# A change to a kernel

A Trainium2 kernel in raw Bass. Each change is traced through the code before it is run; then its result is given, and at the end why.

## The inputs

From the reference program:

~~~python
D_MODEL = 1024
BATCH = 1
SEQ = 1024
DEPTH = 1
BRANCH_WIDTH = D_MODEL // 2
N_BRANCH = 3
HG_HEADS = 4
HG_HEAD_DIM = BRANCH_WIDTH // HG_HEADS
HG_CHUNK = 16
S5_GROUP_CH = 16
S5_GROUPS = BRANCH_WIDTH // S5_GROUP_CH
S5_STATE = 64
RG_BLOCKS = 4
RG_BLOCK_W = BRANCH_WIDTH // RG_BLOCKS
RG_CONV = 4
RG_C = 8.0
IN_COLS = 4 * BRANCH_WIDTH + BRANCH_WIDTH + 2 * BRANCH_WIDTH + N_BRANCH * D_MODEL
N_EXPERTS = 64
N_EXPERT_GROUPS = 8
TOPK_GROUPS = 4
TOP_K = 8
EXPERT_HIDDEN = D_MODEL // 4
ROUTED_SCALE = 2.5
MOE_BLOCK = 128
DN_ALPHA = (2 * DEPTH) ** 0.25
DN_BETA = (8 * DEPTH) ** -0.25
LN_EPS = 1e-5
RMS_EPS = 1e-6
kernel_name = 'hybrid_hgrn2_s5_rglru_moe_deepnorm'
~~~

The reference program's inputs, by name, type and shape:

~~~text
x: float32 [1, 1024, 1024]
w_in: float32 [1, 1024, 6656]
b_gate: float32 [1, 3072]
hgrn_lb_logits: float32 [1, 512]
hgrn_norm_w: float32 [1, 512]
s5_a_re: float32 [1, 32, 64]
s5_a_im: float32 [1, 32, 64]
s5_b_re: float32 [1, 32, 64, 16]
s5_b_im: float32 [1, 32, 64, 16]
s5_c_re: float32 [1, 32, 16, 64]
s5_c_im: float32 [1, 32, 16, 64]
s5_d: float32 [1, 512]
s5_log_dt: float32 [1, 32]
s5_glu_w: float32 [1, 512, 512]
s5_glu_b: float32 [1, 512]
rg_conv_w: float32 [1, 4, 512]
rg_conv_b: float32 [1, 512]
rg_wa: float32 [1, 4, 128, 128]
rg_ba: float32 [1, 512]
rg_wx: float32 [1, 4, 128, 128]
rg_bx: float32 [1, 512]
rg_lambda: float32 [1, 512]
w_branch: float32 [1, 3, 512, 1024]
w_out: float32 [1, 1024, 1024]
ln1_g: float32 [1, 1024]
ln1_b: float32 [1, 1024]
router_w: float32 [1, 1024, 64]
router_bias: float32 [1, 64]
exp_w1: float32 [1, 64, 1024, 256]
exp_w3: float32 [1, 64, 1024, 256]
exp_w2: float32 [1, 64, 256, 1024]
sh_w1: float32 [1, 1024, 256]
sh_w3: float32 [1, 1024, 256]
sh_w2: float32 [1, 256, 1024]
ln2_g: float32 [1, 1024]
ln2_b: float32 [1, 1024]
~~~

## The kernel

This version passes the check below. Parts that the changes do not touch are left out, as marked.

~~~python
from contextlib import ExitStack
import numpy as np
import concourse.bass as bass
from concourse import mybir
F32 = mybir.dt.float32
BF16 = mybir.dt.bfloat16
I32 = mybir.dt.int32
F32R = mybir.dt.float32r
ALU = mybir.AluOpType
ACT = mybir.ActivationFunctionType
AX = mybir.AxisListType.X
P = 128
D = 1024
T = 1024
KD = D // P
W = 512
WT = W // P
HALF = 512
C = 128
NCH = T // C
LEVELS = [1, 2, 4, 8, 16, 32, 64]
G, NS, CH = 32, 64, 16
GP = G // 2
HP = GP // 2
SC = 8
NM = T // SC
E, TOPK, NG = 64, 8, 8
EH = 256
NH = KD * 2 * EH
NW = NH + 2 * D
SHB = T // P
BODY, LASTB, OVR = 6, 5, 32
BIGB = 9
NOV = 4 * BIGB
STEPS = 22 * BODY
OVC = SHB + STEPS
NBT = OVC + BIGB + 1
TRASH = P
PLACED = (LASTB - 2, LASTB - 1)
ACT_MOMENTS = (1, 3, 5)
EROW = 1152
RS = EROW // 32
DEFROW = E * RS
NROW = T + TRASH
SC0 = (16 * 4, 16 * 4)
assert SC0 == (SHB // 2 * 16,) * 2
ALPHA = 2.0 ** 0.25
LN_EPS, RMS_EPS = 1e-5, 1e-6
BIG = 1e30
PI = float(np.pi)
PI_IN = float(np.nextafter(np.float32(np.pi), np.float32(0)))
TP1 = 6.28125
TP2 = float(np.array(int(np.float32(2 * np.pi - TP1).view(np.int32)) & ~0xFFF, np.int32).view(np.float32))
TP3 = float(np.float32(2 * np.pi - TP1 - TP2))
CV = {}
_o = 0
for _n, _k in (("lb", 4), ("nw", 4), ("glub", 4), ("convw", 16), ("convb", 4), ("ba", 4), ("bx", 4), ("lam", 4), ("bgate", 24)):
    CV[_n] = _o
    _o += _k
NCV = _o
RV = {"ln1g": 0, "ln1b": D, "ln2g": 2 * D, "ln2b": 3 * D, "rb": 4 * D}
NRV = 4 * D + E
(DT, TH, RE, SN, CS, ARE, AIM, NR, NI, QR, QI, DEN, T0, T1, CR, CI, U2R, U2I, U4R, U4I) = range(20)
RJ, UR, UI, PR, PIM, PRR, PIR = 20, 29, 38, 47, 56, 65, 73
NPT = 81
# ... lines 66 to 71 stand in the diff
NWT = W_GA + KD
B_GB, B_GA = KD, 2 * KD
NBR = 3 * KD
def head_tile(i, name):
    return i * HEADW + "fqgv".index(name) if name in "fqgv" else (i * HEADW + 4 if i < WT - 1 else W_LAST) + int(name)
def weight_source(n):
    if n < W_LAST:
        i, r = divmod(n, HEADW)
        return (T_F, T_Q, T_G, T_V)[r] + i + 1 if r < 4 else T_GATE + 2 * KD + 2 * i + r - 4
    if n < W_GB:
        return T_GATE + 2 * KD + 2 * (WT - 1) + n - W_LAST
    return T_GATE + KD + n - W_GB if n < W_GA else T_GATE + n - W_GA
def weight_used(n):
    if n < W_LAST:
        i, r = divmod(n, HEADW)
        return ((1, 0), (3, 0), (1, 1), (3, 1), (1, 2), (1, 3))[r][0], i * 4 + U_HL + (0, 0, 1, 1, 2, 3)[r] + 1
    if n < W_GB:
        return 1, (WT - 1) * 4 + U_HL + n - W_LAST + 1
    return 1, (U_GB + n - W_GB if n < W_GA else U_GA + n - W_GA) + 1
def branch_source(m):
    return 2 * KD + m if m < B_GB else KD + m - B_GB if m < B_GA else m - B_GA
def branch_used(m):
    if m < B_GB:
        i, r = divmod(m, 2)
        return i * 4 + U_HL + (2 if i < WT - 1 else 0) + r + 1
    return (U_GB + m - B_GB if m < B_GA else U_GA + m - B_GA) + 1
ONE = 1
class Chain:
    def __init__(self, eng, sem):
        self.eng, self.sem, self.base, self.n = eng, sem, 0, 0
    def add(self, ins):
        self.n += 1
        ins.then_inc(self.sem, 1)
    def wait(self):
        self.eng.wait_ge(self.sem, self.base + self.n)
    def link(self, ins):
        self.add(ins)
        self.wait()
    def enter(self, i, per, first=0):
        self.start, self.per = self.base + self.n - first * per, per
        self.base, self.n = i * per + self.start, 0
    def leave(self, count):
        assert self.n == self.per, (self.n, self.per)
        self.base, self.n = self.start + self.per * count, 0
def build(nc, a, out, dbg=None):
    ctx = ExitStack()
    with ctx:
        def sem(name):
            return ctx.enter_context(nc.semaphore(name))
        def sbx(stack, name, shape, dt=F32):
            return stack.enter_context(nc.sbuf_tensor(name, shape, dt))
        def sb(name, shape, dt=F32):
            return sbx(ctx, name, shape, dt)
        ps = [ctx.enter_context(nc.psum_tensor(f"ps{i}", [P, HALF], F32)) for i in range(8)]
        PB4 = ps[4:8]
        x1d = nc.dram_tensor("x1_rows", [NROW, D], F32, kind="Internal").ap()
        both = nc.dram_tensor("ffn_rows", [2 * NROW, D], F32, kind="Internal").ap()
        accd = both.rearrange("(r a) d -> a r d", a=2)
        tabd = nc.dram_tensor("places_table", [E * EROW + P, 2], F32, kind="Internal").ap()
        yBd = nc.dram_tensor("yB_kept", [P, WT, T], F32, kind="Internal").ap()
        mixd = nc.dram_tensor("mix_kept", [P, KD, T], F32, kind="Internal").ap()
        ident = sb("ident", [P, P])
        ones = sb("ones", [P, P])
        avg = sb("avg", [P, P])
        mask = sb("mask", [P, len(LEVELS), C // 2], BF16)
        diag = sb("diag", [P, C], BF16)
        ones_b = sb("ones_b", [P, P], BF16)
        before = sb("before", [P, P], BF16)
        chan = sb("chan", [P, NCV])
        sp4 = sb("sp4", [P, WT, 8])
        lb1 = sb("lb1", [P, 2, WT])
        eps = sb("eps", [P, 2])
        lay_a = ExitStack()
        ring = sbx(lay_a, "ring", [P, 6, KD, P])
        zeros = ring[:, 5].rearrange("p k c -> p (k c)")
        bring = sbx(lay_a, "bring", [P, 2, WT, P])
        xT = sbx(lay_a, "xT", [P, KD, T])
        u_tok = sbx(lay_a, "u_tok", [P, G, SC, CH])
        yC = sbx(lay_a, "yC", [P, WT, T])
        N4 = sbx(lay_a, "N4", [P, 4, T])
# ... lines 152 to 357 left out
        k_full = [sem(f"bank_full{i}") for i in range(4)]
# ... lines 359 to 482 left out
        def tail_sp(sp):
            sp.wait_ge(k_full[1], U_GA + KD)
            sp.dma_start(ln1[:], a["ln1"]).then_inc(s_ln1, 16)
            sp.wait_ge(k_full[3], U_GA + KD)
            sp.dma_start(rwt[:], a["router_w"]).then_inc(s_ln1, 16)
            sp.dma_start(rb[:], a["rb"]).then_inc(s_ln1, 16)
            def weights(o, slot, part):
                src = a["experts"][o] if isinstance(o, int) else a["experts"][bass.ds(o, 1)].rearrange("o p n -> (o p) n")
                for cols in ((W2,) if part else H13):
                    sp.dma_start(wraw[slot][:, cols], src[:, cols]).then_inc((w_h, w_o)[part][slot], 16)
# ... lines 493 to 584 left out
        def tail_pool(pool, ch):
# ... lines 586 to 594 left out
            pool.wait_ge(k_full[1], U_GA + KD)
            pool.wait_ge(k_full[3], U_GA + KD)
# ... lines 597 to 697 left out
        def tail_pe(pe):
            mm, tr = nc.tensor.matmul, nc.tensor.transpose
            def project_out(t, h):
# ... lines 701 to 711 left out
                ins.then_inc(k_full[b], 1)
# ... lines 713 to 760 left out
            def product(o, left, slot, c0, first, last):
                for n, (x, w) in enumerate(((1, whi), (1, wlo), (0, whi))):
                    ins = mm(o, left(x), w[slot][:, c0:c0 + HALF], start=first and n == 0, stop=last and n == 2)
                return ins
            def hidden(c, k, o, slot):
# ... lines 766 to 769 left out
                for q in range(KD):
# ... lines 771 to 774 left out
                    ins = product(ps[2 + k][:], lambda x: xgT[:, k, x, q, :], slot, q * 2 * EH, q == 0, q == KD - 1)
# ... lines 776 to 783 left out
            def output(c, o, slot):
# ... lines 785 to 788 left out
                for h in range(2):
                    pe.wait_ge(e_y[h], c + ONE)
                    for q in range(2):
                        ins = product(ps[6 + h][:], lambda x: hTs[:, x, q, :], slot, NH + q * D + h * HALF, q == 0, q == 1)
# ... lines 793 to 802 left out
            def overflow_hidden(i, j):
                slot = slot_of(j)
                pe.wait_ge(w_h[slot], fills(i, j) * 32)
# ... lines 806 to 808 left out
                for q in range(0, KD, 2):
                    for t, rows in tiles():
                        k, c0 = q + t % 2, t // 2 * EH
                        ins = mm(ps[5][rows, 0:EH], xoT[:, k, (j - 2) * OVR:(j - 1) * OVR],
                                 wraw[slot][:, k * 2 * EH + c0:k * 2 * EH + c0 + EH], start=q == 0, stop=q == KD - 2)
# ... lines 814 to 820 left out
            def overflow_output(i, j):
                slot = slot_of(j)
                pe.wait_ge(e_hTe, i * BODY + (j + SHB + ONE))
                pe.wait_ge(e_hTl, i * BODY + (j + SHB + ONE))
                pe.wait_ge(w_o[slot], fills(i, j) * 16)
                pe.wait_ge(e_oh, i * 4 + (j - 1 + ONE))
                pe.wait_ge(e_oy, i * 4 + (j - 2 + ONE))
                for q in range(2):
                    for t, rows in tiles():
                        c0 = NH + q * D + t * (D // 4)
                        ins = mm(ps[4][rows, EH:2 * EH], hto[:, q], wraw[slot][:, c0:c0 + D // 4], start=q == 0, stop=q == 1)
# ... lines 832 to 950 left out
        def tail_act(act, ch):
# ... lines 952 to 954 left out
            def mix_high(t):
                act.wait_ge(g_mix, 6 * KD - 1 + t // 4 + ONE)
                if t >= 2:
                    act.wait_ge(k_full[2 * (t % 2) + 1], U_WO + t // 2)
# ... lines 959 to 986 left out
            def split13(slot, fill, n):
                if n == 0:
                    act.wait_ge(w_h[slot], fill * 32)
                A(whi[slot][:, H13[n]], wraw[slot][:, H13[n]], ACT.Copy).then_inc(e_hih, 1)
            def split2(slot, fill):
                act.wait_ge(w_o[slot], fill * 16)
                A(whi[slot][:, W2], wraw[slot][:, W2], ACT.Copy).then_inc(e_hio, 1)
# ... lines 994 to 1158 left out
        def tail_dve(dve, ch):
# ... lines 1160 to 1173 left out
            def normalised(t, between):
# ... lines 1175 to 1180 left out
                for h in range(2):
                    b = 2 * (t % 2) + h
                    dve.wait_ge(k_full[b], U_WO + t // 2 + 1)
# ... lines 1184 to 1336 left out
            def low(slot, cols, done):
                tt(wlo[slot][:, cols], wraw[slot][:, cols], whi[slot][:, cols].bitcast(F32), ALU.subtract).then_inc(done, 1)
            def split13(o, slot, n):
                dve.wait_ge(e_hih, o * 2 + (n + 1))
                low(slot, H13[n], e_loh)
# ... lines 1342 to 1348 left out
            def split2(o, slot):
                dve.wait_ge(e_hio, o + 1)
                low(slot, W2, e_loo)
# ... lines 1352 to 1400 left out
            def nothing():
                pass
# ... lines 1403 to 1549 left out
        def _(sp):
            def load_w(slot, tile, bank, n):
                if n is not None:
                    sp.wait_ge(k_full[bank], n)
                src = a["w_in"][tile] if isinstance(tile, int) else a["w_in"][bass.ds(tile, 1)].rearrange("o p k c -> (o p) k c")
                sp.dma_start(ring[:, slot], src).then_inc(w_full[slot], 16)
            def load_b(slot, tile, n):
                if n is not None:
                    sp.wait_ge(k_full[3], n)
                src = a["w_branch"][tile] if isinstance(tile, int) else a["w_branch"][bass.ds(tile, 1)].rearrange("o p k c -> (o p) k c")
                sp.dma_start(bring[:, slot], src).then_inc(b_full[slot], 16)
            def next_weight(n):
                if n < NWT:
                    sp.wait_ge(k_full[weight_used(n - 4)[0]], weight_used(n - 4)[1])
                    load_w(n % 4, weight_source(n), None, None)
            def next_branch(m):
                if m < NBR:
                    sp.wait_ge(k_full[3], branch_used(m - 2))
# ... lines 1568 to 1585 left out
            for half in range(2):
# ... lines 1587 to 1589 left out
                if half == 0:
# ... lines 1591 to 1593 left out
                    for s, t in enumerate((T_F, T_Q, T_G, T_V)):
                        load_w(s, t, 2 * (s % 2) + 1, U_RG + s // 2 + 1)
            for s in range(4):
                load_w(s, weight_source(s), 2 * (s % 2) + 1, U_H0 + s // 2 + 1)
# ... lines 1598 to 1615 left out
                            next_branch(t + 2)
                        if t == KD - 1 and h == 1:
                            sp.dma_start(yB, yBd).then_inc(s_yBs, 16)
                    elif step == "X3":
                        next_branch(B_GB + 2)
                    elif step == "KV" and last:
                        sp.wait_ge(h_S, WT)
                        sp.wait_ge(h_kG, WT * 7 + ONE)
                        sp.wait_ge(s_mixs, 16 * 2 * KD)
                        sp.dma_start(mixT[:, 0:4], mixd[:, 0:4]).then_inc(s_mixl[0], 16)
                    elif step == "O" and last:
                        sp.wait_ge(h_pe, i * 5 + 4 + ONE)
                        sp.dma_start(mixT[:, 4:KD - 1], mixd[:, 4:KD - 1]).then_inc(s_mixl[1], 16)
                    elif step == "R" and last:
                        sp.wait_ge(h_o, WT + ONE)
                        sp.dma_start(mixT[:, KD - 1:KD], mixd[:, KD - 1:KD]).then_inc(s_mixl[2], 16)
            for i in range(WT):
                head(i, SCHED[i], i == WT - 1)
            for w0, b0 in ((W_GB, B_GB), (W_GA, B_GA)):
                for j in range(w0 == W_GB, KD):
                    next_weight(w0 + j + 4)
                    next_branch(b0 + j + 2)
                if w0 == W_GB:
                    sp.dma_start(wout[:], a["w_out"]).then_inc(s_wo, 16)
                    sp.wait_ge(s_z, 1)
                    sp.dma_start(x1d[T:NROW, :], zeros).then_inc(s_zd, 16)
            tail_sp(sp)
        @block.gpsimd
        def _(pool):
            ch = Chain(pool, s_pool)
            pool.sem_inc(h_kG, ONE)
            g = nc.gpsimd
            ch.add(g.memset(ident[:], 0.0))
            ch.add(g.memset(before[:], 1.0))
            ch.add(g.memset(ones[:], 1.0))
            ch.add(g.memset(avg[:], 1.0 / P))
            ch.add(g.memset(mask[:], 1.0))
            ch.add(g.memset(eps[:, 0:1], LN_EPS))
            ch.add(g.memset(eps[:, 1:2], RMS_EPS))
            ch.link(g.memset(Tg, 0.0))
            ch.add(g.affine_select(out=ident[:], in_=ident[:], compare_op=ALU.not_equal, fill=1.0, base=0,
                                   pattern=[[-1, P]], channel_multiplier=1))
            ch.add(g.affine_select(out=before[:], in_=before[:], compare_op=ALU.is_gt, fill=0.0, base=0,
                                   pattern=[[1, P]], channel_multiplier=-1))
            for n, h in enumerate(LEVELS):
                m = mask[:, n].rearrange("p (b j) -> p b j", j=h)
                nb = C // (2 * h)
                ch.wait()
                ch.link(g.affine_select(out=m, in_=m, compare_op=ALU.is_ge, fill=0.0, base=0,
                                        pattern=[[-2 * h, nb], [0, h]], channel_multiplier=1))
                ch.add(g.affine_select(out=m, in_=m, compare_op=ALU.is_ge, fill=0.0, base=h - 1,
                                       pattern=[[2 * h, nb], [0, h]], channel_multiplier=-1))
            ch.wait()
            ch.add(g.tensor_copy(ones_b[:], ones[:]))
            g.tensor_copy(diag[:], ident[:]).then_inc(s_const, 1)
            def head(i):
                pool.wait_ge(h_kG, i * 7 + ONE)
                ch.link(g.memset(Gd[:], 1.0))
                for n, h in enumerate(LEVELS):
                    Gv, Fv = (x[:, :].rearrange("p (b j) -> p b j", j=2 * h) for x in (Gd, Fd))
                    nb = T // (2 * h)
                    pool.wait_ge(h_F, i * 7 + (n + 1))
                    g.tensor_tensor(Gv[:, :, 0:h], Gv[:, :, 0:h], Fv[:, :, 2 * h - 1:2 * h].broadcast_to([P, nb, h]),
                                    ALU.mult).then_inc(h_G, 1)
                    pool.wait_ge(h_G, i * 7 + (n + 1))
                    pool.wait_ge(h_lvl, i * 8 + (n + 2))
                    if 0 < n < len(LEVELS) - 1:
                        kv, Gw, Kw = (x[:, :].rearrange("p (b j) -> p b j", j=4 * h)[:, :, 0:2 * h] for x in (kk, Gd, kG))
                        g.tensor_tensor(Kw, kv, Gw, ALU.mult).then_inc(h_kG, 1)
                    else:
                        g.tensor_tensor(kG[:], kk[:], Gd[:], ALU.mult).then_inc(h_kG, 1)
                    pool.wait_ge(h_kG, i * 7 + (n + 1) + ONE)
            pool.wait_ge(s_yB, WT)
            for i in range(WT):
                head(i)
            tail_pool(pool, ch)
        @block.tensor
        def _(pe):
            mm, tr = nc.tensor.matmul, nc.tensor.transpose
            for one in (h_pe, e_hT, e_Y, e_oS, e_oY):
                pe.sem_inc(one, ONE)
            def claim(b, n):
                pe.wait_ge(k_free[b], n)
            def project(slot, nw, h, b, n):
                if h == 0:
                    pe.wait_ge(w_full[slot], nw)
# ... lines 1702 to 1708 stand in the diff
                    for t in range(2):
                        if k == 0:
                            pe.wait_ge(w_full[t], 16)
                        for h in range(2):
                            ins = mm(ps[2 * t + h][:], ring[:, t, k, :], xT[:, k, h * HALF:(h + 1) * HALF], start=k == 0, stop=k == KD - 1)
                            if k == KD - 1:
                                ins.then_inc(k_full[2 * t + h], 1)
            for t in range(2, 4):
                for h in range(2):
                    project((2, 5)[t - 2], 16, h, 2 * (t % 2) + h, U_RX + t // 2)
            pe.wait_ge(s_const, 1)
            rgw = ring[:, 4].rearrange("p (a j) c -> p a j c", a=2)
            def rg_gates(j):
                pe.wait_ge(s_conv, j + 1)
                if j:
                    pe.wait_ge(s_rgact, 2 * j)
                else:
                    pe.wait_ge(w_full[4], 16)
                for m in range(2):
                    for h in range(2):
                        ins = mm(ps[4 + 2 * m + h][:], rgw[:, m, j, :], xcs[j][:, h * HALF:(h + 1) * HALF], start=True, stop=True)
                ins.then_inc(s_rgmm, 1)
            for q in range(4):
                pe.wait_ge(w_full[q], 32 if q < 3 else 16)
            for j in range(WT):
                rg_gates(j)
                for s in (2 * j, 2 * j + 1):
                    claim(s % 4, U_SU + s // 4)
                    for k in range(KD):
                        ins = mm(ps[s % 4][:], xT[:, k, s::SC], ring[:, 0:4, k, :], start=k == 0, stop=k == KD - 1)
                    ins.then_inc(k_full[s % 4], 1)
            def by_rows(q):
                return PB4[2 * (q % 2) + q // 8][:, (q // 2 % 4) * P:(q // 2 % 4 + 1) * P]
            def s5_half(half):
                lo = 2 * HP * half
                if half:
                    pe.wait_ge(s_y5, 1)
                else:
                    pe.wait_ge(s_rgact, 2 * WT)
                    for q in range(4):
                        pe.wait_ge(k_free[q], U_SU + 2)
                for q in range(2 * HP):
                    ins = tr(PB4[q // 4][:, (q % 4) * P:(q % 4 + 1) * P], u_tok[:, lo + q].rearrange("p s c -> p (s c)"), ident[:])
                ins.then_inc(s_pe5, 1)
                yield
                pe.wait_ge(s_ev5, 3 * half + 1)
                pe.wait_ge(s_tab, half + 1)
                for part, src in ((0, InR), (1, InI)):
                    for q in range(HP):
                        ins = tr(PB4[2 * part + q // 4][:, (q % 4) * P:(q % 4 + 1) * P], src[:, q].rearrange("p s c -> p (s c)"), ident[:])
                ins.then_inc(s_pe5, 1)
                yield
                pe.wait_ge(s_ev5, 3 * half + 2)
                pe.wait_ge(s_tab, 2 * half + 1)
                for q in range(2 * HP):
                    r = slice(NS * (q % 2), NS * (q % 2) + NS)
                    o = by_rows(q)[0:CH]
                    mm(o, Bb[r, 0, HP * half + q // 2, :], OutR[r, q // 2, 0:SC, :], start=True, stop=False)
                    ins = mm(o, Bb[r, 1, HP * half + q // 2, :], OutI[r, q // 2, 0:SC, :], start=False, stop=True)
                ins.then_inc(s_pe5, 1)
                yield
                pe.wait_ge(s_ev5, 3 * half + 3)
                for part in range(2):
                    for q in range(2 * HP):
                        o = PB4[2 * part + q // 8][NS * (q % 2):NS * (q % 2) + NS, (q // 2 % 4) * P:(q // 2 % 4 + 1) * P]
                        ins = mm(o, InT[:, part, q // 2, NS * (q % 2):NS * (q % 2) + NS], uT[:, q, :], start=True, stop=True)
                ins.then_inc(s_pe5, 1)
                yield
                pe.wait_ge(s_H, half + 1)
                pe.wait_ge(s_toep, 16 * SC * (half + 1))
                for q in range(2 * HP):
                    r = slice(NS * (q % 2), NS * (q % 2) + NS)
                    o = by_rows(q)
                    mm(o, uT[:, q, :], Tg[:, q, :], start=True, stop=False)
                    mm(o, Hs[r, 0, q // 2, :], OutR[r, q // 2, 1:SC + 1, :], start=False, stop=False)
                    ins = mm(o, Hs[r, 1, q // 2, :], OutI[r, q // 2, 1:SC + 1, :], start=False, stop=True)
                ins.then_inc(s_pe5, 1)
                yield
# ... lines 1787 to 1800 stand in the diff
                if cj >= 2:
                    pe.wait_ge(s_ev5, 6 + cj - 1)
                else:
                    pe.wait_ge(s_y5, 2)
# ... lines 1805 to 1817 stand in the diff
            for e in range(WT):
                if e >= 2:
                    pe.wait_ge(s_glua, e - 1)
                for h in range(2):
                    for k in range(WT):
                        ins = mm(PB4[2 * (e % 2) + h][:], glu[:, k, e * P:(e + 1) * P], yT[:, k, h * HALF:(h + 1) * HALF],
                                 start=k == 0, stop=k == WT - 1)
                ins.then_inc(s_pe5, 1)
            def three(o, w, x, first, last):
                for n, (p, q) in enumerate(((1, 1), (1, 0), (0, 1))):
                    ins = mm(o, w[p], x[q], start=first and n == 0, stop=last and n == 2)
                return ins
            def x_product(w, h, b, n):
                if h == 0:
                    pe.wait_ge(s_wlo, w + 1)
                claim(b, n)
                cols = slice(h * HALF, (h + 1) * HALF)
                for k in range(KD):
                    ins = three(ps[b][:], (ringr[:, w % 4, k, :], rhi[:, w % 2, k, :]), (xl[:, k, cols], xh[:, k, cols]), k == 0, k == KD - 1)
                ins.then_inc(k_full[b], 1)
            def branch(m, h, y, n):
                if h == 0:
                    pe.wait_ge(s_blo, m + 1)
                claim(2 + h, n)
                cols = slice(h * HALF, (h + 1) * HALF)
                for k in range(WT):
                    ins = three(ps[2 + h][:], (bringr[:, m % 2, k, :], bhi[:, m % 2, k, :]), (y[0][:, k, cols], y[1][:, k, cols]),
                                k == 0, k == WT - 1)
                ins.then_inc(k_full[2 + h], 1)
            def head(i, sched, last):
                for step in sched:
                    if step[0] in "wbyPR":
                        continue
                    if step == "V":
                        pe.wait_ge(k_free[3], i * 4 + (U_HL - 2))
                        pe.wait_ge(h_ev, i * 4 + ONE)
                        for n in range(NCH):
                            ins = tr(ps[4 + n // 4][:, (n % 4) * P:(n % 4 + 1) * P], vN[:, n * P:(n + 1) * P], ident[:])
                        ins.then_inc(h_pe, 1)
                    elif step[0] == "L":
                        l = int(step[1])
                        if l == 0:
                            pe.wait_ge(h_ev, i * 4 + 1 + ONE)
                            pe.wait_ge(h_k, i + 1)
                            pe.wait_ge(h_q, i + 1)
                            for n in range(NCH):
                                ins = mm(ps[4 + n // 4][:, (n % 4) * P:(n % 4 + 1) * P], kk[:, n * P:(n + 1) * P], qs[:, n * P:(n + 1) * P],
                                         start=True, stop=True)
                        else:
                            pe.wait_ge(h_lfree, i * 8 + max(1, l - 1))
                            pe.wait_ge(h_qF, i * 8 + l + ONE)
                            if l > 1:
                                pe.wait_ge(h_kG, i * 7 + (l - 1) + ONE)
                            left = kk if l == 1 else kG
                            qc = qF[:, ((l - 1) % 2) * HALF:((l - 1) % 2 + 1) * HALF]
                            for n in range(NCH):
                                ins = mm(ps[4 + l % 2][:, n * 64:(n + 1) * 64], left[:, n * P:(n + 1) * P], qc[:, n * 64:(n + 1) * 64],
                                         start=True, stop=True)
                        ins.then_inc(h_lvl, 1)
                    elif step == "KT":
                        pe.wait_ge(h_lfree, i * 8 + 8)
                        pe.wait_ge(h_kG, i * 7 + 7 + ONE)
                        for n in range(NCH):
                            ins = tr(ps[4 + n // 4][:, (n % 4) * P:(n % 4 + 1) * P], kG[:, n * P:(n + 1) * P], ident[:])
                        ins.then_inc(h_pe, 1)
                    elif step == "KV":
                        pe.wait_ge(h_ev, i * 4 + 2 + ONE)
                        for n in range(NCH - 1):
                            ins = mm(ps[4 + n // 4][:, (n % 4) * P:(n % 4 + 1) * P], kGt[:, n, :], vtok[:, n, :], start=True, stop=True)
                        ins.then_inc(h_pe, 1)
                    elif step == "O":
                        pe.wait_ge(h_S, i + 1)
                        pe.wait_ge(h_qF, i * 8 + 8 + ONE)
                        pe.wait_ge(h_o, i + ONE)
                        for n in range(NCH):
                            o = ps[6 + n // 4][:, (n % 4) * P:(n % 4 + 1) * P]
                            ins = mm(o, vtok[:, n, :], St[:, n * P:(n + 1) * P], start=True, stop=n == 0)
                            if n:
                                ins = mm(o, Sall[:, n, :], qF[:, n * P:(n + 1) * P], start=False, stop=True)
                        ins.then_inc(h_pe, 1)
# ... lines 1898 to 1933 left out
        def _(act):
# ... lines 1935 to 1938 left out
            def evac(out, b, n, func=ACT.Copy, own=None, **kw):
                act.wait_ge(k_full[b], n + 1)
# ... lines 1941 to 1971 left out
            for j in range(WT):
                rg_gates(j)
                for s in (2 * j, 2 * j + 1):
                    act.wait_ge(k_full[s % 4], U_SU + s // 4 + 1)
                    A(u_tok[:, :, s, :], ps[s % 4][:].rearrange("p (g c) -> p g c", g=G), ACT.Copy).then_inc(k_free[s % 4], 1)
            def s5_half(half):
# ... lines 1978 to 1982 left out
                yield
# ... lines 1984 to 1987 left out
                yield
# ... lines 1989 to 1993 left out
                yield
# ... lines 1995 to 2003 left out
            def gate_and_head_evacs():
                for s in range(WT):
                    act.wait_ge(s_conv, s + 1)
                    for h in range(2):
                        yield evac(rgx[:, s, h * HALF:(h + 1) * HALF], 2 * (s % 2) + h, U_RG + s // 2, ACT.Gelu_apprx_tanh)
                act.wait_ge(s_rgy, WT)
                for s in range(4):
                    for h in range(2):
                        yield head_evac(s, h, 2 * (s % 2) + h, U_H0 + s // 2, None)
            evacs = gate_and_head_evacs()
            for half in range(2):
                for n, step in enumerate(s5_half(half)):
                    for _ in range((PB_FIRST, PB_SECOND)[half][n]):
                        next(evacs)
# ... lines 2018 to 2021 left out
                for n in (3, 4):
                    for _ in range((PB_FIRST, PB_SECOND)[half][n]):
                        next(evacs)
# ... lines 2025 to 2032 left out
            next(evacs)
            y_turned(0)
            y_turned(1)
            next(evacs)
            y_turned(2)
            y_turned(3)
            next(evacs)
            def x_high(k):
                A(xh[:, k], xT[:, k], ACT.Copy).then_inc(s_xh, 1)
            def w_high(n):
                act.wait_ge(w_full[n % 4], (64 if n % 4 < 3 else 48) + 16 * (n // 4 + 1))
                if n >= 2:
                    act.wait_ge(k_full[weight_used(n - 2)[0]], weight_used(n - 2)[1])
                flat = lambda x: x.rearrange("p k c -> p (k c)")
                A(flat(rhi[:, n % 2]), flat(ring[:, n % 4]), ACT.Copy).then_inc(s_whi, 1)
            def b_high(m):
                act.wait_ge(b_full[m % 2], 16 * (m // 2 + 1))
                if m >= 2:
                    act.wait_ge(k_full[3], branch_used(m - 2))
# ... lines 2052 to 2056 left out
            def silus(i):
                q, g = (U_H0 + 1, U_H0 + 2) if i == 0 else (i * 4 + U_HL - 3, i * 4 + U_HL - 2)
# ... lines 2059 to 2127 left out
            for m, (br, w0, b0, u) in enumerate(((1, W_GB, B_GB, U_GB), (0, W_GA, B_GA, U_GA))):
                if m:
                    act.wait_ge(k_full[3], U_GB + KD)
# ... lines 2131 to 2142 left out
        def _(dve):
# ... lines 2144 to 2294 left out
            def conv(j):
                dve.wait_ge(k_free[2 * (j % 2) + 1], U_RX + j // 2 + 1)
                dve.wait_ge(k_free[2 * (j % 2)], U_RX + j // 2 + 1)
                if j == 2:
                    dve.wait_ge(k_full[3], U_RX + 2)
# ... lines 2300 to 2326 left out
            def rg_gated(j):
                for h in range(2):
                    dve.wait_ge(k_free[2 * (j % 2) + h], U_RG + j // 2 + 1)
# ... lines 2330 to 2389 left out
            def mixin(h, n, j, before, first):
                dve.wait_ge(g_mix, before * 2 + ONE)
                dve.wait_ge(k_full[2 + h], n + 1)
# ... lines 2393 to 2403 left out
            def decays(i):
                f = U_H0 + 1 if i == 0 else i * 4 + U_HL - 3
# ... lines 2406 to 2436 left out
            def head(i, sched, last):
                K = i * 8
                for step in sched:
# ... lines 2440 to 2485 left out
                    elif step == "R":
                        dve.wait_ge(h_ev, i * 4 + 4 + ONE)
                        L(V.reciprocal(St[:], St[:]))
                        nw = chan[:, CV["nw"] + i:CV["nw"] + i + 1] if isinstance(i, int) else chan[:, bass.ds(i + CV["nw"], 1)]
                        for b in range(2):
                            ins = stt(tmp[:, b * HALF:(b + 1) * HALF], ps[6 + b][:], nw, St[:, b * HALF:(b + 1) * HALF], ALU.mult, ALU.mult)
# ... lines 2492 to 2580 left out
def kernel(**inputs):
    import concourse.bacc as bacc
    from concourse.bass_utils import run_bass_kernel_spmd
# ... lines 2584 to 2590 left out
~~~

## The check

Each version is built for the chip and then run in the instruction-level simulator with its race detector on. The run must end, and the outputs must be finite and agree with the reference within bounds. A version can fail by a data race, a semaphore race, a deadlock, NaN or inf, wrong values, a read of memory that it has not written, or a refusal by the build. The simulator fills memory that was never written with NaN and refuses most reads of bytes that still belong to an earlier tile.

## Change 1, to the kernel above

~~~diff
--- before.py
+++ after.py
@@ -66,6 +66,7 @@
 U_RX, U_SU, U_RG, U_H0, U_HL, U_GB, U_GA, U_WO, U_RT = 0, 2, 4, 6, 8, 22, 30, 38, 42
 T_Q, T_F, T_V, T_G, T_SU, T_RG, T_RX, T_GATE = 0, 4, 8, 12, 16, 20, 24, 28
 PB_FIRST, PB_SECOND = (1, 1, 1, 3, 1), (1, 1, 1, 3, 0)
+PB_CHUNKS = (8, 8, 8, 24, 8), (8, 8, 8, 26, 0)
 HEADW = 6
 W_LAST = HEADW * (WT - 1)
 W_GB, W_GA = W_LAST + 2, W_LAST + 2 + KD
@@ -1702,7 +1703,9 @@
                 claim(b, n)
                 for k in range(KD):
                     ins = mm(ps[b][:], ring[:, slot, k, :], xT[:, k, h * HALF:(h + 1) * HALF], start=k == 0, stop=k == KD - 1)
-                ins.then_inc(k_full[b], 1)
+                    if k == KD - 1:
+                        ins.then_inc(k_full[b], 1)
+                    yield
             for q in range(4):
                 pe.wait_ge(s_x[q], 16)
                 for k in (2 * q, 2 * q + 1):
@@ -1787,14 +1790,14 @@
             def gate_and_head_products():
                 for s in range(WT):
                     for h in range(2):
-                        yield project(s, 48 if s < 3 else 32, h, 2 * (s % 2) + h, U_RG + s // 2)
+                        yield from project(s, 48 if s < 3 else 32, h, 2 * (s % 2) + h, U_RG + s // 2)
                 for s in range(4):
                     for h in range(2):
-                        yield project(s, 64 if s < 3 else 48, h, 2 * (s % 2) + h, U_H0 + s // 2)
+                        yield from project(s, 64 if s < 3 else 48, h, 2 * (s % 2) + h, U_H0 + s // 2)
             products = gate_and_head_products()
             for half in range(2):
                 for n, step in enumerate(s5_half(half)):
-                    for _ in range((PB_FIRST, PB_SECOND)[half][n]):
+                    for _ in range(PB_CHUNKS[half][n]):
                         next(products)
             def turn_y(cj):
                 pe.wait_ge(s_gelu5, 2)
@@ -1805,13 +1808,16 @@
                 for s in range(SC):
                     ins = tr(PB4[2 * (cj % 2) + s // 4][:, (s % 4) * P:(s % 4 + 1) * P], ytok[:, s, cj * P:(cj + 1) * P], ident[:])
                 ins.then_inc(s_pe5, 1)
-            next(products)
+            for _ in range(6):
+                next(products)
             turn_y(0)
             turn_y(1)
-            next(products)
+            for _ in range(KD):
+                next(products)
             turn_y(2)
             turn_y(3)
-            next(products)
+            for _ in range(KD):
+                next(products)
             glu = ring[:, 4:6].rearrange("p a k c -> p (a k c)").rearrange("p (k n) -> p k n", k=WT)
             pe.wait_ge(w_full[5], 32)
             pe.wait_ge(s_ev5, 10)
~~~

### Trace

1. The hunks, in order.
 - Hunk 1 adds `PB_CHUNKS`, a pair of 5-tuples of Python counts. No memory is touched.
 - Hunk 2 alters `project` on the tensor queue: the increment of `k_full[b]` moves inside the k loop under `if k == KD - 1`, and `yield` follows each matmul. It touches `ps[b]` for b in 0..3, `ring`, `xT`, `w_full`, `k_free` and `k_full`.
 - Hunk 3 makes `gate_and_head_products` use `yield from project(...)` and takes counts from `PB_CHUNKS`.
 - Hunk 4 replaces three `next(products)` with 6, KD and KD calls around `turn_y`.

2. Counts of hunks 1, 3 and 4. KD = D // P = 8, so each `project` now yields 8 times. `gate_and_head_products` holds 4*2 + 4*2 = 16 projects, or 128 yields. The first half takes 8+8+8+24+8 = 56, the second 8+8+8+26+0 = 50, together 106. Then 6+8+8 = 22 gives 128. The last `next` resumes the sixteenth project, emits k = 7 with its increment, and stops at the yield after it. No `StopIteration` arises and no matmul of these sixteen is lost.

3. Do the zip positions fit? `s5_half` has five bare `yield`s, so n runs 0..4 and each inner tuple has five entries. In old terms, PB_FIRST sums to 7 projects (56/8 = 7). PB_SECOND sums to 6 (48), and the new 50 sits two matmuls into the fourteenth project; the 6 after the loop finish that one. The order of the projects is kept.

4. Is the split group safe? Project 14 is index 13: head tile s = 2, h = 1, bank 2*(2%2)+1 = 1. Its k = 0 and 1 come before the last wait of the second half's tail, and k = 2..7 after. Between them the printed tensor work is the fifth `s5_half` step of the second half (n = 4 takes 0), which writes `by_rows(q)`, that is PB4 = ps[4:8], and then the six. The Trainium skill's PSUM page says a `first_mm` matmul clears the bits of its own 2 KiB bank over the quadrants it writes. Each `psN` is [P, 512] fp32, one full bank, so a start on banks 4..7 clears nothing in bank 1. The open group survives, and `k_full[1]` rises only at k = 7, so no reader is released early.

5. Hunk 2 has another effect: `project` contains `yield`, so the whole function is now a generator function. Calling it runs none of its body. Which callers iterate it? The two in `gate_and_head_products` do, through `yield from`. A third caller stands just after the first loop of the tensor block:
 `for t in range(2, 4): for h in range(2): project((2, 5)[t - 2], 16, h, 2 * (t % 2) + h, U_RX + t // 2)`.
 Is it altered by the diff? Hunk 2 ends at the start of the `for q in range(4)` loop, and hunk 3 begins at `gate_and_head_products`, much later. The listing shows this loop as a plain call with its result dropped, and it stays so.

6. Run that loop by hand.
 - t = 2, h = 0: `project(2, 16, 0, 0, 1)` makes a generator object that is discarded. There is no `wait_ge(w_full[2], 16)`, no `claim(0, 1)`, no matmul and no increment.
 - t = 2, h = 1: the same for bank 1.
 - t = 3: slot 5, banks 2 and 3, the same.
 So four projections are missing from the tensor stream: the RX tiles 2 and 3. Python raises nothing for a discarded generator, so the build of the stream goes on.

7. The semaphore values that follow. The first loop (tiles t = 0, 1 into banks `2 * t + h`) increments each of `k_full[0..3]` once. In the passing code the loop of step 6 brings each to 2. Now each stays at 1 when the tensor queue reaches the next instructions.

8. What does the tensor queue do next? It waits for `s_const` (from the pool block, which depends on no projection), then for `w_full[q]` at 32 for q < 3 and 16 for q = 3. The sync lines that refill those slots are among the omitted ones (1568 to 1585); they may themselves wait on `k_full`, through `load_w`'s `sp.wait_ge(k_full[bank], n)`. If a refill of slot 2 waits for the missing project, the tensor queue already stops here. Those lines are not shown, so the next step does not lean on them.

9. If it passes, `rg_gates(0)` waits for `s_conv` at 1, which `conv(0)` gives after `k_free[1]` and `k_free[0]` reach `U_RX + 0 + 1` = 1; that is reachable from the first fill. Then s = 0 runs `claim(0, U_SU + 0)`, that is `pe.wait_ge(k_free[0], 2)`.

10. Can `k_free[0]` reach 2? Evacuation on the scalar engine begins `act.wait_ge(k_full[b], n + 1)`, and the numbering gives one fill and one free per unit: U_RX covers 0 and 1, U_SU starts at 2. The second RX evacuation of bank 0 needs `k_full[0]` >= 2. `k_full` is raised only by tensor matmuls, and the matmul that would raise it from 1 to 2 is now the `s = 0` product, which sits behind this very claim. The printed `k_free[s % 4]` increment of the SU evacuation needs `U_SU + 0 + 1` = 3. The RX evacuation lines themselves lie in an omitted range, but `conv(j)` confirms them: for j = 2 it waits for `k_free[1]` and `k_free[0]` >= 2 and for `k_full[3]` >= 2 before it can proceed.

11. Cross-check by an independent chain. Suppose the claim somehow passed for every bank. `rg_gates(2)` waits for `s_conv` at 3, and `conv(2)` needs `k_full[3]` >= `U_RX + 2` = 2. By then `rg_gates(0)` with s = 0, 1 and `rg_gates(1)` with s = 2, 3 would have run, giving each bank one more increment, so this value alone could be met late. The claim in step 9 therefore is the firm stopping point, or the earlier refill wait of step 8.

12. Could anything else fail before the stall? With no tensor work issued for RX tiles 2 and 3, no reader is released on those banks: the evacuation wait holds. Stale PSUM is not consumed and no unordered pair of accesses appears ahead of the stall. The build sees ordinary instructions and legal operands: the same matmul shapes, fp32, ps banks 0..3.

13. Weighing. The chunk arithmetic is exact and the split accumulation group is alone in its bank, so the intended reordering holds. The fault is the unconverted call of `project`, which emits nothing. `k_full[0]` stays at 1, the scalar engine waits for 2, and the tensor queue waits for `k_free[0]` >= 2 ahead of the only matmul that could raise `k_full[0]`. That cycle is the same on every schedule. Forecast: the run hangs early, in the RX / SU section, before any output is produced.

Verdict before the run: it deadlocks (chance of passing: 3 in 100).

### Result

The version deadlocked.

~~~text
DeadlockException: Deadlock detected!
simulate(): machine quiescent with 17 timeline(s) still parked — deadlock:
  core 0 I-10707: parked on SemWait { wait: SyncWait { sync_type: semaphore, id: 141, ant_name: Some("bank_free1"), wait_mode: sem_ge_imm, wait_value: Some(2), wait_reg: None }, receive_overhead_ns: 11 }
  core 0 I-1260: parked on SemWait { wait: SyncWait { sync_type: semaphore, id: 161, ant_name: Some("yB_done"), wait_mode: sem_ge_imm, wait_value: Some(4), wait_reg: None }, receive_overhead_ns: 8 }
  core 0 I-2133: parked on SemWait { wait: SyncWait { sync_type: semaphore, id: 130, ant_name: Some("w_full2"), wait_mode: sem_ge_imm, wait_value: Some(32), wait_reg: None }, receive_overhead_ns: 12 }
  core 0 I-71: parked on SemWait { wait: SyncWait { sync_type: semaphore, id: 137, ant_name: Some("bank_full1"), wait_mode: sem_ge_imm, wait_value: Some(2), wait_reg: None }, receive_overhead_ns: 0 }
  core 0 I-8761: parked on SemWait { wait: SyncWait { sync_type: semaphore, id: 136, ant_name: Some("bank_full0"), wait_mode: sem_ge_imm, wait_value: Some(2), wait_reg: None }, receive_overhead_ns: 8 }
[cut]
~~~

## Trying a fix

Steps 5 to 7 found this fault: the bare `project(...)` call for t = 2 and 3 only makes generators. The message agrees: waits for `bank_full0` and `bank_full1` at 2, `bank_free1` at 2 and `w_full2` at 32 stay parked. The repair must iterate that call so that its matmuls and increments are emitted.

~~~diff
--- before.py
+++ after.py
@@ -1719,5 +1719,6 @@
             for t in range(2, 4):
                 for h in range(2):
-                    project((2, 5)[t - 2], 16, h, 2 * (t % 2) + h, U_RX + t // 2)
+                    for _ in project((2, 5)[t - 2], 16, h, 2 * (t % 2) + h, U_RX + t // 2):
+                        pass
             pe.wait_ge(s_const, 1)
             rgw = ring[:, 4].rearrange("p (a j) c -> p a j c", a=2)
~~~

Running each generator to its end restores the wait, the claim, eight matmuls and one increment per call, so every `k_full` reaches 2 before the SU claims. No other printed call of `project` is left bare. The new risk is the finer interleaving that the stall hid: a chunk's claim may now precede a transpose that its evacuation depends on. The counts end at 128 and whole projects precede each old point, so this risk looks small. Chance of passing: 90 in 100.

The patched version passed the check.

The run confirms that iterating the bare call removes the deadlock and that the 16 products, split into 128 matmuls, pass the check; the patched version was not run on a chip. The patch cures the fault and gives up nothing of the change. Among the printed callers of `project` no other needs mending. The only claim that moves is that of the fourteenth product, now ahead of the second half's fifth step. That step holds matmuls, not a transpose as the try has it. The forecast's risk did not show. No run tested a hunk alone.

## Why change 1 failed

The deciding rule is Python's, read from the code: calling a function whose body holds `yield` runs none of that body until the result is iterated. In the passing kernel `project` had no `yield`, so a bare call issued its matmuls. A chip would hang as well: no instruction that can still be reached meets the waits, and the Trainium skill's page on hangs lists unsatisfiable semaphore waits first among the usual causes.

The trace in hindsight. The deciding steps are 5 and 6.

Step 13 is false in "the tensor queue waits for `k_free[0]` >= 2". The message shows `w_full2` still below 32, so the queue stops earlier, at its own wait for `w_full[2]` >= 32, and that claim is never reached. Of the two stopping points that step 11 names, the earlier refill wait is the right one.

Step 8 left this open because the sync lines are omitted; the parked wait on `bank_full1` >= 2 makes its refill wait likely. Step 10 leaned on omitted evacuation lines, and the parked wait on `bank_full0` >= 2 agrees with it. The counts 56, 50, 106, 22 and 128 hold, and the patched version keeps the split of the fourteenth product.

To carry over. When a change adds `yield` to a helper that issues instructions, find every caller, also outside the diff, and check that each one iterates the result; a bare call then emits nothing, and the increments inside it vanish.
